# Two-layer trunk of windowed attention, gated convolution, dense and expert feed-forward

A Trainium2 kernel in raw Bass, and a series of changes to it. Each change is traced through the code, then its result is given.

Each engine runs its own block and raw semaphores order them. The sync queue streams weights into `raw`, a ring of 6 slots; the scalar engine copies each slot into `w_part[0]`, the vector engine subtracts to get the remainder in `w_part[1]`, and the tensor engine multiplies by the pairs in `TERMS`. In each layer `front` does the norm, attention with sinks, and a depthwise convolution whose input `hpad` is copied in shifted form into `hrep` by DMAs and multiplied by the `wconv` that Pool builds. Layer 0 then runs the dense feed-forward; layer 1 routes tokens to experts, with `overflow_passes` for experts that exceed one tile. The eight PSUM banks of `ps` are shared by hand between the steps.

## The inputs

The reference program's inputs, by name, type and shape:

~~~text
x: float32 [1, 256, 1024]
attn_norm_g: float32 [2, 1024]
w_in: float32 [2, 1024, 1792]
q_norm_g: float32 [2, 64]
k_norm_g: float32 [2, 64]
sinks: float32 [2, 8]
conv_w: float32 [2, 31, 512]
conv_b: float32 [2, 512]
conv_ln_g: float32 [2, 512]
conv_ln_b: float32 [2, 512]
w_out: float32 [2, 1024, 1024]
ffn_norm_g: float32 [2, 1024]
dense_w_gate: float32 [1, 1024, 2816]
dense_w_up: float32 [1, 1024, 2816]
dense_w_down: float32 [1, 2816, 1024]
w_router: float32 [1, 1024, 8]
moe_w_gate: float32 [1, 8, 1024, 3584]
moe_w_up: float32 [1, 8, 1024, 3584]
moe_w_down: float32 [1, 8, 3584, 1024]
~~~

## The kernel

This version passes the check below. Parts that the changes do not touch are left out, as marked.

~~~python
from contextlib import ExitStack
import concourse.bass as bass
from concourse import mybir
F32 = mybir.dt.float32
F32R = mybir.dt.float32r
I32 = mybir.dt.int32
ALU = mybir.AluOpType
ACT = mybir.ActivationFunctionType
AX = mybir.AxisListType
P = 128
WINDOW = 128
RAW_RING = 6
PART_RING = 3
SLOT = 2048
TERMS = ((0, 0), (0, 1), (1, 0))
def hybrid_trunk(nc, x, attn_norm_g, w_in, q_norm_g, k_norm_g, sinks, conv_w, conv_b, conv_ln_g,
                 conv_ln_b, w_out, ffn_norm_g, dense_w_gate, dense_w_up, dense_w_down,
                 w_router, moe_w_gate, moe_w_up, moe_w_down, out):
    _, S, D = x.shape
    L, _, IN_W = w_in.shape
    HD = q_norm_g.shape[1]
    NH = sinks.shape[1]
    TAPS, CW = conv_w.shape[1], conv_w.shape[2]
    AW = NH * HD
    KVW = (IN_W - AW - 2 * CW) // 2
    NKV = KVW // HD
    DFF = dense_w_gate.shape[2]
    NE, EFF = moe_w_gate.shape[1], moe_w_gate.shape[3]
    NB = S // P
    KC = D // P
    CC = CW // P
    HP = NH // 2
    PAD = TAPS - 1
    QUAD = 32
    TG = (TAPS + 3) // 4
    CG = CW // QUAD
    REP = S + 4 * (TG - 1)
    T1_BANK = (0, 1, 4, 6)
    EPS = 1e-6
    assert NB == 2 and KC == 8 and CC == 4 and HD == 64 and NKV == 2 and NH == 8 and L == 2
    FRONT_SLOTS = 11
    DG = DFF // 256
    EG = EFF // 512
    S_FRONT = [0, FRONT_SLOTS + 3 * DG]
    S_DENSE = FRONT_SLOTS
    S_MOE = S_FRONT[1] + FRONT_SLOTS
    PAIR = 6 * 2 * EG
    S_OVER = S_MOE + NE * EG * 6
    OVER = 6 * EG
    def at(i, per, const):
        return const if i is None else i * per + const
    with ExitStack() as ctx:
        def sb(name, shape, dt=F32):
            return ctx.enter_context(nc.sbuf_tensor(name, shape, dt))
        def sem(name):
            return ctx.enter_context(nc.semaphore(name))
# ... lines 57 to 73 left out
        ones = sb("ones", [P, P])
        mean_w = sb("mean_w", [P, P])
        tri = sb("tri", [P, P])
        pcol = sb("pcol", [P, 3, L, CC])
        taps = sb("taps", [P, L, TG, CC, 4])
        mask = sb("mask", [P, QUAD])
        qkg = sb("qkg", [P, 2, L])
        sink_b = sb("sink_b", [P, L, NH])
        eps_t = sb("eps_t", [P, 1])
        ss = sb("ss", [P, 4, NB])
        rms = sb("rms", [P, 4, NB])
        rstd = sb("rstd", [P, 4, NB])
        qkss = sb("qkss", [P, NB * (NH + NKV)])
        qkr = sb("qkr", [P, NB * (NH + NKV)])
        mx = sb("mx", [P, NB, NH])
        psums = sb("psums", [P, NB, NH])
        pinv = sb("pinv", [P, NB, NH])
        wr = sb("wr", [P, KC, NE])
        iota_c = sb("iota_c", [P, P])
        base_e = sb("base_e", [P, NE])
        base_ei = sb("base_ei", [P, NE], I32)
        tri8 = sb("tri8", [P, NE, NE])
        lg = sb("lg", [P, NB, NE])
        cmp_a = sb("cmp_a", [P, NB, NE, NE])
        cmp_b = sb("cmp_b", [P, NB, NE, NE])
        rank = sb("rank", [P, NB, NE])
        selr = sb("selr", [P, 2, NB, NE])
        sel = sb("sel", [P, NB, NE])
        possel = sb("possel", [P, NB, NE])
        pos = sb("pos", [P, NB, NE])
        tmp8 = sb("tmp8", [P, 2, NB, NE])
        top_l = sb("top_l", [P, 2, NB])
        top_w = sb("top_w", [P, 2, NB])
        zt = sb("zt", [P, NB])
        den = sb("den", [P, NB])
        row_d = sb("row_d", [P, NE])
        row_f = sb("row_f", [P, 2, NB])
        row_i = sb("row_i", [P, 2, NB], I32)
        over_f = sb("over_f", [P, NE])
        over_i = sb("over_i", [P, NE], I32)
        before_i = sb("before_i", [P, NE + 1], I32)
        before_f = sb("before_f", [P, NE + 1])
        ps = ctx.enter_context(nc.psum_tensor("ps", [P, 8, 512], F32))
        MAX_OVER = (2 * S) // (P + 1)
        y_dram = nc.dram_tensor("y_slots", ((NE + MAX_OVER) * P, D), F32, kind="Internal").ap()
        zero_r = sb("zero_r", [P, P], F32R)
        CONST_LOADS = 16 * (3 + 4)
        DVE_CONSTS = 7
        GATHER_AT = 3
        h_flat = h_td[:, :, :].rearrange("p b d -> p (b d)")
        sig = h_flat[:, D:D + CC * S].rearrange("p (c t) -> p c t", c=CC)
        q_n = h_flat[:, 0:NB * AW].rearrange("p (b n) -> p b n", b=NB)
        q_sq = h_flat[:, D:D + NB * AW].rearrange("p (b n) -> p b n", b=NB)
        ln_sq = h_flat[:, 0:CC * S].rearrange("p (c t) -> p c t", c=CC)
        ln_sd = h_flat[:, D:D + S]
        ln_r = h_flat[:, D + S:D + 2 * S]
        k_sq = work_a[:, 0:NB * KVW].rearrange("p (b n) -> p b n", b=NB)
        kdup = work_a[:, 512:1024].rearrange("p (b g r d) -> p b g r d", b=NB, g=NKV, r=2)
        kT = work_a[:, 1024:1536].rearrange("p (g t) -> p g t", g=NKV)
        qT = work_a[:, 2048:3072].rearrange("p (j t) -> p j t", j=HP)
        hT = [hT_both[:, n * KC * S:(n + 1) * KC * S].rearrange("p (k t) -> p k t", k=KC) for n in range(2)]
        act_part = [act_both[:, n * 1024:(n + 1) * 1024].rearrange("p (u f) -> p u f", u=2) for n in range(2)]
        hrep = [t[:, 0:CG // 2 * REP].bitcast(F32).rearrange("p (c g s) -> p c g s", c=2, g=4) for t in (act_both, hT_both)]
        tap_rows = work_b[:, 0:L * P].rearrange("n (l m) -> n l m", l=L)
        VEC = 3 * L * CC
# ... lines 139 to 163 left out
        dve_consts = sem("dve_consts")
        prm_turned = sem("prm_turned")
        prm_ready = sem("prm_ready")
        sq_done = sem("sq_done")
        rms_done = sem("rms_done")
        rstd_done = sem("rstd_done")
        h_done = sem("h_done")
        h_turned = sem("h_turned")
        hT_high_done = sem("hT_high_done")
        hT_low_done = sem("hT_low_done")
        sig_done = sem("sig_done")
        glu_done = sem("glu_done")
        first_replicated = sem("first_replicated")
        second_replicated = [sem("second_replicated0"), sem("second_replicated1")]
        wconv_built = sem("wconv_built")
        conv_done = sem("conv_done")
        conv_copied = sem("conv_copied")
        qk_sq_done = sem("qk_sq_done")
        v_done = sem("v_done")
        qk_ss_done = sem("qk_ss_done")
        qk_rms_done = sem("qk_rms_done")
        qk_step = sem("qk_step")
        qk_turned = sem("qk_turned")
        qkT_done = sem("qkT_done")
        scored = sem("scored")
        biased = sem("biased")
# ... lines 190 to 241 left out
        VAL, GATE = AW + 2 * KVW, AW + 2 * KVW + CW
        def passes_in_all(eng):
            eng.wait_ge(over_ready, 1)
            return eng.value_load(before_i[0:1, NE:NE + 1], min_val=0, max_val=MAX_OVER)
        def overflow_passes(eng, n_passes, one_pass):
            with eng.If(n_passes > 0):
                with eng.Fori(0, NE) as e:
                    over = eng.value_load(over_i[0:1, bass.ds(e, 1)], min_val=0, max_val=1)
                    with eng.If(over > 0):
                        m = eng.value_load(before_i[0:1, bass.ds(e, 1)], min_val=0, max_val=MAX_OVER - 1)
                        one_pass(e, m)
                eng.sem_inc(passes_ended, 1)
        def head_place(h):
            return h % 2 * (NH // 2) + h // 2
        def raw_slot(s, k):
            return raw[:, s % RAW_RING, :].rearrange("p (k n) -> p k n", k=k)
        def part_slot(part, s, k):
            return w_part[part][:, s % PART_RING, :].rearrange("p (k n) -> p k n", k=k)
        def shifted_copy(half, j, g):
            return (hrep[half][QUAD * j:QUAD * (j + 1), :, g, :],
                    hpad[QUAD * g:QUAD * (g + 1), 2 * half:2 * half + 2, j:j + REP])
        block = ctx.enter_context(nc.Block())
        @block.sync
        def _(sp):
            def load(s, src, k, i=None, per=0):
                if s >= RAW_RING:
                    sp.wait_ge(w_low_done, at(i, per, s - RAW_RING + 1))
                if i is not None:
                    sp.sem_inc(slot_claimed, 1)
                sp.dma_start(raw_slot(s, k), src).then_inc(landed[s % RAW_RING], 16)
            def front(l):
                b = S_FRONT[l]
                for j in range(2):
                    load(b + j, w_in_v[l, :, 4 * j:4 * j + 4, 0:512], 4)
                if l == 0:
                    constants()
                load(b + 2, w_in_v[l, :, :, AW:AW + 2 * KVW], 8)
                for half in range(2):
                    for n, col in enumerate((VAL, GATE)):
                        load(b + 3 + 2 * half + n, w_in_v[l, :, :, col + half * CW // 2:col + (half + 1) * CW // 2], 8)
                for j in range(4):
                    load(b + 7 + j, w_out_v[l, :, 2 * j:2 * j + 2, :], 2)
            def replicate_first(l):
                sp.wait_ge(glu_done, 2 * l + 1)
                for j in range(4):
                    for g in range(4):
                        sp.dma_start(*shifted_copy(0, j, g)).then_inc(first_replicated, 16)
            def replicate_second(l):
                sp.wait_ge(glu_done, 2 * l + 2)
                for j in range(2):
                    for g in range(4):
                        sp.dma_start(*shifted_copy(1, j, g)).then_inc(second_replicated[0], 16)
            def dense_gate_up(s, col, i=None):
                load(s, dg_v[:, :, bass.ds(col, 256)], 8, i, 6)
                load(s + 1, du_v[:, :, bass.ds(col, 256)], 8, i, 6)
            def dense_down(s, row, i=None):
                load(s, dd_v[:, bass.ds(row, 2), :], 2, i, 6)
            def gate_up(s, e, g, i, per, half=(0, 1)):
                for n in half:
                    v = (eg_v, eu_v)[n]
                    for j in range(2):
                        load(s + 2 * n + j, v[e, :, 4 * j:4 * j + 4, 512 * g:512 * g + 512], 4, i, per)
            def down(s, e, g, i, per):
                for j in range(2):
                    load(s + j, ed_v[e, :, 4 * g + 2 * j:4 * g + 2 * j + 2, :], 2, i, per)
            def expert_steps(s, experts, following, i, per):
                groups = [(e, g) for e in experts for g in range(EG)]
                for n, (e, g) in enumerate(groups):
                    after = groups[n + 1] if n + 1 < len(groups) else following
                    if after is not None:
                        gate_up(s + 6 * n, *after, i, per)
                    down(s + 6 * n + (4 if after is not None else 0), e, g, i, per)
            def bcast(ap):
                return ap.partition_broadcast(P)
            def constants():
                for r, v in enumerate((conv_b, conv_ln_g, conv_ln_b)):
                    sp.dma_start(vec_rows[L * CC * r:L * CC * (r + 1), :], v.rearrange("l (c p) -> (l c) p", p=P)).then_inc(consts_loaded, 16)
                for r in range(2):
                    for n, g in enumerate((q_norm_g, k_norm_g)):
                        sp.dma_start(vec_rows[VEC + n * L:VEC + (n + 1) * L, r * HD:(r + 1) * HD], g).then_inc(consts_loaded, 16)
                for l in range(L):
                    sp.dma_start(sink_b[:, l, :], bcast(sinks[l])).then_inc(sinks_loaded, 16)
                sp.dma_start(wr[:, :, :], w_router.rearrange("o (k p) e -> p (o k) e", p=P)).then_inc(sinks_loaded, 16)
            sp.dma_start(xr[:, 0, :], x_v[:, 0, :]).then_inc(x_loaded[0], 16)
            sp.dma_start(gnorm[:, 0, :], bcast(attn_norm_g[0])).then_inc(gain_loaded[0], 16)
            sp.dma_start(xr[:, 1, :], x_v[:, 1, :]).then_inc(x_loaded[1], 16)
            front(0)
            replicate_first(0)
            dense_gate_up(S_DENSE, 0)
            replicate_second(0)
            with sp.Fori(0, (DG - 1) // 2) as i:
                for u in range(2):
                    dense_gate_up(S_DENSE + 2 + 3 * u, i * 512 + 256 * (u + 1), i)
                    dense_down(S_DENSE + 4 + 3 * u, i * 4 + 2 * u, i)
            dense_down(S_DENSE + 3 * DG - 1, 2 * (DG - 1))
            sp.wait_ge(h_done, 4)
            sp.dma_start(gnorm[:, 0, :], bcast(attn_norm_g[1])).then_inc(gain_loaded[0], 16)
            front(1)
            replicate_first(1)
            gate_up(S_MOE, 0, 0, None, 0, (0,))
            replicate_second(1)
            gate_up(S_MOE, 0, 0, None, 0, (1,))
            def one_pass(e, m):
                gate_up(S_OVER, e, 0, m, OVER)
                expert_steps(S_OVER + 4, (e,), None, m, OVER)
            with sp.Fori(0, NE // 2 - 1) as i:
                expert_steps(S_MOE + 4, (i * 2, i * 2 + 1), (i * 2 + 2, 0), i, PAIR)
            expert_steps(S_MOE + 4 + (NE // 2 - 1) * PAIR, (NE - 2, NE - 1), None, None, 0)
            overflow_passes(sp, passes_in_all(sp), one_pass)
            for t in range(NB):
                sp.wait_ge(combined, 2 * t + 2)
                sp.dma_start(out_v[:, t, :], xr[:, t, :]).then_inc(out_stored, 16)
            sp.wait_ge(out_stored, 16 * NB)
        @block.gpsimd
        def _(pool):
# ... lines 357 to 362 left out
            pool.memset(tri8[:, :, :], 1.0).then_inc(pool_consts, 1)
            pool.iota(iota_c[:, :].bitcast(I32), pattern=[[1, P]], base=0, channel_multiplier=0).then_inc(pool_consts, 1)
            pool.iota(base_ei[:, :], pattern=[[P, NE]], base=0, channel_multiplier=0).then_inc(pool_consts, 1)
            pool.iota(ndist[:, :].bitcast(I32), pattern=[[1, 2 * P]], base=-P, channel_multiplier=-1).then_inc(pool_consts, 1)
            pool.wait_ge(pool_consts, 5)
            pool.affine_select(out=tri[:, :], in_=tri[:, :], compare_op=ALU.is_ge, fill=0.0, base=-1,
                               pattern=[[1, P]], channel_multiplier=-1).then_inc(pool_consts, 1)
            pool.affine_select(out=tri8[:, :, :], in_=tri8[:, :, :], compare_op=ALU.is_ge, fill=0.0, base=-1,
                               pattern=[[1, NE], [-1, NE]], channel_multiplier=0).then_inc(pool_consts, 1)
            pool.tensor_copy(iota_c[:, :], iota_c[:, :].bitcast(I32)).then_inc(pool_consts, 1)
            pool.tensor_copy(base_e[:, :], base_ei[:, :]).then_inc(pool_consts, 1)
            pool.tensor_copy(ndist[:, :], ndist[:, :].bitcast(I32)).then_inc(pool_consts, 1)
            pool.wait_ge(pool_consts, 10)
            pool.affine_select(out=ndist[:, :], in_=ndist[:, :], compare_op=ALU.is_ge, fill=-1e30, base=P,
                               pattern=[[-1, 2 * P]], channel_multiplier=1).then_inc(pool_consts, 1)
            pool.wait_ge(pool_consts, 11)
            pool.affine_select(out=ndist[:, :], in_=ndist[:, :], compare_op=ALU.is_ge, fill=-1e30, base=WINDOW - 1 - P,
                               pattern=[[1, 2 * P]], channel_multiplier=-1).then_inc(pool_consts, 1)
            pool.wait_ge(dve_consts, DVE_CONSTS)
            for l in range(L):
                for i in range(TG):
                    n = min(4, TAPS - 4 * i)
                    pool.dma_start(tap_rows[CG * i:CG * (i + 1), l, 0:QUAD * n].rearrange("g (j c) -> g j c", j=n),
                                   conv_w[l, 4 * i:4 * i + n, :].rearrange("j (g c) -> g j c", c=QUAD)).then_inc(taps_loaded, 16)
            def conv(l):
                pool.wait_ge(h_done, 4 * l + 2)
                pool.wait_ge(prm_ready, 4)
                for c in range(CC):
                    if c == 2:
                        pool.wait_ge(glu_done, 2 * l + 2)
                        for j in range(2, 4):
                            for g in range(4):
                                pool.dma_start(*shifted_copy(1, j, g)).then_inc(second_replicated[1], 16)
                    if c > 1:
                        pool.wait_ge(conv_done, CC * l + c - 1)
                    pool.tensor_tensor(wconv[:, c % 2], mask[:, :].unsqueeze(1).unsqueeze(1).to_broadcast([P, TG, 4, QUAD]),
                                       taps[:, l, :, c, :].unsqueeze(3).to_broadcast([P, TG, 4, QUAD]), ALU.mult).then_inc(wconv_built, 1)
                pool.wait_ge(conv_done, CC * (l + 1))
                pool.dma_start(gnorm[:, 1, :], ffn_norm_g[l].partition_broadcast(P)).then_inc(gain_loaded[1], 16)
            conv(0)
            pool.wait_ge(cat_low_done, 4)
            pool.memset(cacc[:, :, :], 0.0).then_inc(pool_consts, 1)
            pool.wait_ge(pool_consts, 13)
            for m in range(MAX_OVER):
                pool.dma_start(y_dram[(NE + m) * P:(NE + m + 1) * P, :], cacc[:, :, :].rearrange("p c t -> p (c t)")).then_inc(zeros_stored, 16)
# ... lines 408 to 410 left out
            def store(m):
                pool.wait_ge(y_copied, m + 2)
                pool.dma_start(y_dram[bass.ds(m * P, P), :], y_sb).then_inc(y_stored, 16)
                pool.wait_ge(y_stored, (m + 1) * 16)
                pool.sem_inc(y_free, 1)
# ... lines 416 to 427 left out
        def _(act):
            def high(s, i=None, per=0):
                act.wait_ge(landed[s % RAW_RING], at(i, per // RAW_RING * 16, 16 * (s // RAW_RING + 1)))
                if s >= PART_RING:
                    act.wait_ge(w_used, at(i, per, s - PART_RING + 1))
                act.activation(w_part[0][:, s % PART_RING, :], raw[:, s % RAW_RING, :], ACT.Copy).then_inc(w_high_done, 1)
            def norm(q, slots, split=True):
                for b in range(NB):
# ... lines 436 to 440 left out
                    act.wait_ge(sq_done, 2 * q + b + 1)
                    act.activation(rms[:, q, b:b + 1], ss[:, q, b:b + 1], ACT.Sqrt, scale=1.0 / D, bias=eps_t[:, :]).then_inc(rms_done, 1)
                for j in range(KC // 2):
                    if j % 2 == 0 and j // 2 < len(slots):
# ... lines 445 to 447 left out
                    if split:
                        act.activation(hT[0][:, 2 * j:2 * j + 2, :], src, ACT.Copy).then_inc(hT_high_done, 1)
                    else:
                        act.activation(hT_plain[:, 2 * j:2 * j + 2, :], src, ACT.Copy).then_inc(hT_plain_done, 1)
            def conv_copy(l, c):
                act.wait_ge(conv_done, CC * l + c // 2 * 2 + 2)
                act.activation(cacc[:, c, :], ps[:, 2 + c // 2, c % 2 * S:(c % 2 + 1) * S], ACT.Identity, bias=pcol[:, 0, l, c:c + 1]).then_inc(conv_copied, 1)
            tables = [0]
            def load_table(function):
                tables[0] += 1
                act.activation(warm[:, tables[0] - 1:tables[0]], eps_t[:, :], function)
            def front(l):
# ... lines 460 to 471 left out
                act.activation(k_sq, kv[:, :, 0:KVW], ACT.Square).then_inc(qk_sq_done, 1)
                act.activation(v_sb[:, :, :], kv[:, :, KVW:2 * KVW], ACT.Copy).then_inc(v_done, 1)
                act.wait_ge(qk_ss_done, 2 * l + 2)
                act.activation(qkr[:, :], qkss[:, :], ACT.Sqrt, scale=1.0 / HD, bias=eps_t[:, :]).then_inc(qk_rms_done, 1)
                high(b + 5)
                load_table(ACT.Sigmoid)
                def gate(half):
                    act.wait_ge(w_used, b + 5 + 2 * half)
                    act.activation(sig[:, 2 * half:2 * half + 2, :], ps[:, 6 + half, :].rearrange("p (c t) -> p c t", c=2), ACT.Sigmoid).then_inc(sig_done, 1)
                gate(0)
                high(b + 6)
                act.wait_ge(qk_turned, 2 * l + 1)
                act.activation(kT[:, :, :], ps[:, 3, :].rearrange("p (g t) -> p g t", g=NKV), ACT.Copy, scale=qkg[:, 1, l:l + 1]).then_inc(qkT_done, 1)
                act.wait_ge(qk_turned, 2 * l + 2)
                act.activation(qT[:, :, :], ps[:, 0:2, :].rearrange("p a (j t) -> p (a j) t", j=2), ACT.Copy, scale=qkg[:, 0, l:l + 1]).then_inc(qkT_done, 1)
                high(b + 7)
                gate(1)
                load_table(ACT.Exp)
                high(b + 8)
                for t in range(NB):
                    act.wait_ge(max_done, NB * l + t + 1)
                    for h in range(NH):
                        act.activation(scores[t][:, h, :], scores[t][:, h, :], ACT.Exp, bias=mx[:, t, h:h + 1],
                                       accum_out=psums[:, t, h:h + 1]).then_inc(exp_done, 1)
                def turn_copied(m):
                    act.wait_ge(p_turned, 3 * l + m + 1)
                    bank = (0, 4, 6)[m]
                    act.activation(pT[:, m, :, :], ps[:, bank:bank + 2, :].rearrange("p a (h q) -> p (a h) q", h=4), ACT.Copy).then_inc(pT_done, 1)
                def attended(t):
                    act.wait_ge(pv_done, NB * l + t + 1)
                    act.activation(cat[0][:, 0:HP, t * P:(t + 1) * P], ps[:, t, :].rearrange("p (j q) -> p j q", j=HP), ACT.Copy).then_inc(cat_high_done, 1)
                if l:
                    act.wait_ge(zeros_stored, 16 * MAX_OVER)
                turn_copied(0)
                conv_copy(l, 0)
                conv_copy(l, 1)
                attended(0)
                high(b + 9)
                turn_copied(1)
                turn_copied(2)
                conv_copy(l, 2)
                conv_copy(l, 3)
                attended(1)
                load_table(ACT.Sqrt)
                act.wait_ge(ln_step, 2 * l + 1)
                act.activation(ln_sq, cacc[:, :, :], ACT.Square).then_inc(ln_sq_done, 1)
                act.wait_ge(ln_sum, 2 * l + 2)
                act.activation(ln_sd, ps[:, 3, 0:S], ACT.Sqrt, bias=eps_t[:, :]).then_inc(ln_sd_done, 1)
                high(b + 10)
                load_table(ACT.Silu)
                act.wait_ge(ln_step, 2 * l + 2)
                for c in range(CC):
                    act.activation(cacc[:, c, :], cacc[:, c, :], ACT.Silu, scale=pcol[:, 1, l, c:c + 1],
                                   bias=pcol[:, 2, l, c:c + 1]).then_inc(silu_c, 1)
                    if c % 2:
                        act.wait_ge(silu_c, CC * l + c + 1)
                        act.activation(cat[0][:, CC + c - 1:CC + c + 1, :], cacc[:, c - 1:c + 1, :], ACT.Copy).then_inc(cat_high_done, 1)
                load_table(ACT.Sqrt)
            def gather_high(i, per, e):
                for j in range(2):
                    act.wait_ge(gathered, at(i, 2 * per, 2 * e + j + 1))
                    act.activation(xg[0][:, 4 * j:4 * j + 4, e % 2, :], ps[:, (3, 6)[j], :].rearrange("p (k c) -> p k c", k=4), ACT.Copy).then_inc(xg_high_done, 1)
            def expert_steps(s, n, e, experts, following, i, pers):
                per_s, per_n, per_e = pers
                for k in range(experts * EG):
# ... lines 537 to 540 left out
                    act.wait_ge(act_turned, at(i, per_n, n + k + 1))
                    act.activation(act_part[0][:, k % 2, :], ps[:, 2, :], ACT.Copy).then_inc(act_high_done, 1)
                    if not last:
                        high(t + 3, i, per_s)
# ... lines 545 to 552 left out
                    if k % EG == EG - 1:
                        x_ = e + k // EG
                        act.wait_ge(w_used, at(i, per_s, t + (2 if last else 6)))
                        act.wait_ge(y_free, at(i, per_e, x_ + 1))
                        act.activation(y_sb, ps[:, 4:6, :].rearrange("p a n -> p (a n)"), ACT.Copy).then_inc(y_copied, 1)
            act.wait_ge(dve_consts, 1)
            act.sem_inc(y_copied, 1)
# ... lines 560 to 567 left out
            act.wait_ge(prod_done, 1)
            act.activation(act_part[0][:, 0, :], prod_t, ACT.Copy).then_inc(act_high_done, 1)
            high(b + 4)
            with act.Fori(0, (DG - 1) // 2) as i:
                for u in range(2):
# ... lines 573 to 577 left out
                    act.wait_ge(prod_done, at(i, 2, u + 2))
                    act.activation(act_part[0][:, 1 - u, :], prod_t, ACT.Copy).then_inc(act_high_done, 1)
                    high(t + 5, i, 6)
            front(1)
# ... lines 582 to 596 left out
            def one_pass(e, m):
                for j in range(3):
                    high(S_OVER + j, m, OVER)
                gather_high(m, 1, NE)
                high(S_OVER + 3, m, OVER)
                act.wait_ge(w_used, at(m, OVER, S_OVER + 2))
                act.activation(silu_t, ps[:, 0, :], ACT.Silu).then_inc(silu_done, 1)
                high(S_OVER + 4, m, OVER)
                high(S_OVER + 5, m, OVER)
                expert_steps(S_OVER + 4, NE * EG, NE, 1, False, m, (OVER, EG, 1))
            overflow_passes(act, n_passes, one_pass)
        @block.vector
        def _(dve):
            steps = [0]
            def link(ins):
                steps[0] += 1
                ins.then_inc(dve_step, 1)
                dve.wait_ge(dve_step, steps[0])
            def low(s, i=None, per=0):
                dve.wait_ge(w_high_done, at(i, per, s + 1))
                r, q = s % RAW_RING, s % PART_RING
                dve.tensor_tensor(w_part[1][:, q, :], raw[:, r, :], w_part[0][:, q, :], ALU.subtract).then_inc(w_low_done, 1)
            def norm(q, slots, split=True):
                if q > 0:
                    for b in range(NB):
# ... lines 622 to 625 left out
                        bank = 4 + 2 * b
                        dve.tensor_tensor(xr[:, b, :], xr[:, b, :], ps[:, bank:bank + 2, :].rearrange("p a n -> p (a n)"), ALU.add).then_inc(x_added, 1)
                for b in range(NB):
                    dve.wait_ge(rms_done, 2 * q + b + 1)
# ... lines 630 to 657 left out
            def normalise(l, t):
                n = P * (t + 1)
                dve.wait_ge(exp_done, NH * (NB * l + t + 1))
                link(dve.reciprocal(pinv[:, t, :], psums[:, t, :]))
                dve.tensor_tensor(scores[t][:, :, 0:n], scores[t][:, :, 0:n],
                                  pinv[:, t, :].unsqueeze(2).to_broadcast([P, NH, n]), ALU.mult).then_inc(probs_done, 1)
            def front(l):
                b = S_FRONT[l]
                if l == 0:
                    norm(0, (0, 1))
                    low(2)
                else:
                    norm(2, (b + 2,))
                low(b + 3)
                dve.wait_ge(qk_sq_done, 2 * l + 1)
                dve.tensor_reduce(qkss[:, 0:NB * NH], q_sq.rearrange("p b (h d) -> p (b h) d", d=HD), AX.X, ALU.add).then_inc(qk_ss_done, 1)
                low(b + 4)
                dve.wait_ge(qk_sq_done, 2 * l + 2)
                dve.tensor_reduce(qkss[:, NB * NH:], k_sq.rearrange("p b (h d) -> p (b h) d", d=HD), AX.X, ALU.add).then_inc(qk_ss_done, 1)
                dve.wait_ge(qk_rms_done, l + 1)
                link(dve.reciprocal(qkr[:, :], qkr[:, :]))
                kr = qkr[:, NB * NH:].rearrange("p (b g) -> p b g", b=NB).unsqueeze(3).to_broadcast([P, NB, NKV, HD])
                k_ps = ps[:, 2, :].rearrange("p (b m d) -> p b m d", b=NB, d=HD)[:, :, 0:NKV, :]
                for r in range(2):
                    dve.tensor_tensor(kdup[:, :, :, r, :], k_ps, kr, ALU.mult).then_inc(qk_ready, 1)
                q3 = q_n.rearrange("p b (h d) -> p (b h) d", d=HD)
                dve.tensor_tensor(q3, ps[:, 0:2, :].rearrange("p b (h d) -> p (b h) d", d=HD),
                                  qkr[:, 0:NB * NH].unsqueeze(2).to_broadcast([P, NB * NH, HD]), ALU.mult).then_inc(qk_ready, 1)
                if l == 0:
                    dve.wait_ge(prm_turned, 1)
                    dve.tensor_copy(taps[:, :, :, :, :].rearrange("p l i c g -> p (l i c g)"), ps[:, 3, 0:L * P]).then_inc(prm_ready, 1)
                    dve.tensor_copy(pcol[:, :, :, :].rearrange("p v l c -> p (v l c)"), ps[:, 3, L * P:L * P + VEC]).then_inc(prm_ready, 1)
                    dve.tensor_scalar(qkg[:, 0, :], ps[:, 3, L * P + VEC:L * P + VEC + L], HD ** -0.5, None, ALU.mult).then_inc(prm_ready, 1)
                    dve.tensor_copy(qkg[:, 1, :], ps[:, 3, L * P + VEC + L:L * P + VEC + 2 * L]).then_inc(prm_ready, 1)
                low(b + 5)
                def glu(half):
                    dve.wait_ge(sig_done, 2 * l + half + 1)
                    dve.tensor_tensor(hpad[:, 2 * half:2 * half + 2, PAD:PAD + S], ps[:, 4 + half, :].rearrange("p (c t) -> p c t", c=2),
                                      sig[:, 2 * half:2 * half + 2, :], ALU.mult).then_inc(glu_done, 1)
                glu(0)
                low(b + 6)
                if l == 0:
                    dve.wait_ge(sinks_loaded, 16 * 3)
                bias_and_max(l, 0)
                bias_and_max(l, 1)
                low(b + 7)
                glu(1)
                normalise(l, 0)
                low(b + 8)
                normalise(l, 1)
                low(b + 9)
                for t in range(NB):
                    dve.wait_ge(cat_high_done, 4 * l + t + 1)
                    dve.tensor_tensor(cat[1][:, 0:HP, t * P:(t + 1) * P], ps[:, t, :].rearrange("p (j q) -> p j q", j=HP),
                                      cat[0][:, 0:HP, t * P:(t + 1) * P], ALU.subtract).then_inc(cat_low_done, 1)
                dve.wait_ge(ln_sum, 2 * l + 1)
                dve.tensor_tensor(cacc[:, :, :], cacc[:, :, :], ps[:, 2, 0:S].unsqueeze(1).to_broadcast([P, CC, S]), ALU.subtract).then_inc(ln_step, 1)
                dve.wait_ge(ln_sd_done, l + 1)
                link(dve.reciprocal(ln_r, ln_sd))
                dve.tensor_tensor(cacc[:, :, :], cacc[:, :, :], ln_r.unsqueeze(1).to_broadcast([P, CC, S]), ALU.mult).then_inc(ln_step, 1)
                low(b + 10)
                for c in range(0, CC, 2):
                    dve.wait_ge(cat_high_done, 4 * l + 3 + c // 2)
                    dve.tensor_tensor(cat[1][:, CC + c:CC + c + 2, :], cacc[:, c:c + 2, :], cat[0][:, CC + c:CC + c + 2, :], ALU.subtract).then_inc(cat_low_done, 1)
            def route():
                dve.wait_ge(routed, 1)
# ... lines 724 to 768 left out
            def gather_low(i, per, e):
                for j in range(2):
                    dve.wait_ge(xg_high_done, at(i, 2 * per, 2 * e + j + 1))
                    dst = xg[1][:, 4 * j:4 * j + 4, e % 2, :]
                    dve.tensor_tensor(dst, ps[:, (3, 6)[j], :].rearrange("p (k c) -> p k c", k=4),
                                      xg[0][:, 4 * j:4 * j + 4, e % 2, :], ALU.subtract).then_inc(xg_low_done, 1)
            def expert_steps(s, n, e, experts, following, i, pers):
                per_s, per_n, per_e = pers
                for k in range(experts * EG):
# ... lines 778 to 794 left out
                    low(t + 7, i, per_s)
            dve.memset(eps_t[:, :], EPS).then_inc(dve_consts, 1)
            dve.memset(ones[:, :], 1.0).then_inc(dve_consts, 1)
            dve.memset(mean_w[:, :], 1.0 / CW).then_inc(dve_consts, 1)
            dve.memset(hpad[:, :, 0:PAD], 0.0).then_inc(dve_consts, 1)
            dve.memset(hpad[:, :, PAD + S:], 0.0).then_inc(dve_consts, 1)
            dve.memset(tap_rows[3 * QUAD:4 * QUAD, :, 3 * QUAD:4 * QUAD], 0.0).then_inc(dve_consts, 1)
            dve.memset(zero_r[:, :].bitcast(F32), 0.0).then_inc(dve_consts, 1)
            dve.wait_ge(ident_ready, 2)
            dve.tensor_reduce(mask[:, :], ident[:, :].rearrange("p (j c) -> p c j", c=QUAD), AX.X, ALU.add).then_inc(prm_ready, 1)
            front(0)
            b = S_DENSE
# ... lines 807 to 844 left out
            def one_pass(e, m):
                dve.tensor_scalar(pos[:, :, :], possel[:, :, :], -float(P), None, ALU.add).then_inc(shifted, 1)
                dve.wait_ge(shifted, m + 1)
                for b in range(NB):
                    dve.tensor_tensor(onehot[:, b], iota_c[:, :].unsqueeze(1).to_broadcast([P, NE, P]),
                                      pos[:, b, :].unsqueeze(2).to_broadcast([P, NE, P]), ALU.is_equal).then_inc(onehot_done, 1)
                for j in range(3):
                    low(S_OVER + j, m, OVER)
                gather_low(m, 1, NE)
                low(S_OVER + 3, m, OVER)
                low(S_OVER + 4, m, OVER)
                dve.wait_ge(w_used, at(m, OVER, S_OVER + 4))
                dve.wait_ge(silu_done, at(m, EG, DG + NE * EG + 1))
                dve.tensor_tensor(prod_t, ps[:, 1, :], silu_t, ALU.mult).then_inc(prod_done, 1)
                low(S_OVER + 5, m, OVER)
                expert_steps(S_OVER + 4, NE * EG, NE, 1, False, m, (OVER, EG, 1))
# ... lines 861 to 869 left out
        def _(pe):
            def mm(out_, lhsT, rhs, start, stop=False):
                return pe.matmul(out_, lhsT, rhs, start=start, stop=stop, skip_group_check=True)
# ... lines 873 to 879 left out
            def slot(s, k, i=None, per=0):
                pe.wait_ge(w_low_done, at(i, per, s + 1))
                return [part_slot(0, s, k), part_slot(1, s, k)]
            def order(last_slot):
                return [(0, 0), (0, 1), (1, 0), (1, 1)] if last_slot else [(0, 0), (1, 0), (0, 1), (1, 1)]
# ... lines 885 to 892 left out
            def front(l):
# ... lines 894 to 909 left out
                if l == 0:
# ... lines 911 to 914 left out
                    pe.transpose(ps[:, 3, L * P:L * P + VEC + 2 * L], vec_rows, ident[0:VEC + 2 * L, 0:VEC + 2 * L]).then_inc(prm_turned, 1)
                def channels(half, m):
                    w = slot(b + 3 + 2 * half + m, 8)
                    for c in range(2):
                        o = ps[:, 4 + 2 * m + half, c * S:(c + 1) * S]
                        for k in range(KC):
                            last = terms(o, hT, (slice(None), k, slice(None)), w, (slice(None), k, slice(c * P, (c + 1) * P)),
                                         k == 0 and c == 0, k == KC - 1, weights_move=False)
                    last.then_inc(w_used, 1)
# ... lines 924 to 933 left out
                for t in range(NB):
                    for j in range(HP):
                        last = pe.transpose(ps[:, j // 2, (j % 2) * S + t * P:(j % 2) * S + (t + 1) * P], q_n[:, t, j * P:(j + 1) * P], ident[:, :])
                last.then_inc(qk_turned, 1)
# ... lines 938 to 940 left out
                for t in range(NB):
                    n = P * (t + 1)
                    per_bank = 512 // n
                    if t:
                        pe.wait_ge(glu_done, 2 * l + 1)
                    for h in range(NH):
                        r, m = h % 2, head_place(h)
                        o = ps[:, T1_BANK[m // per_bank] if t else 2 + m // per_bank, (m % per_bank) * n:(m % per_bank + 1) * n]
                        last = mm(o, qT[r * HD:(r + 1) * HD, h // 2, t * P:(t + 1) * P], kT[r * HD:(r + 1) * HD, h // (NH // NKV), 0:n], True, True)
                    last.then_inc(scored, 1)
                channels(1, 1)
                def conv_chunk(c):
                    if c == 0:
                        pe.wait_ge(first_replicated, 16 * 16 * (l + 1))
                    if c == 2:
                        for half in second_replicated:
                            pe.wait_ge(half, 16 * 8 * (l + 1))
                    pe.wait_ge(wconv_built, CC * l + c + 1)
                    for i in range(TG):
                        for g in range(4):
                            last = mm(ps[QUAD * g:QUAD * (g + 1), 2 + c // 2, c % 2 * S:(c % 2 + 1) * S], wconv[:, c % 2, i, g, :],
                                      hrep[c // 2][:, c % 2, g, 4 * i:4 * i + S], i == 0, i == TG - 1)
                    last.then_inc(conv_done, 1)
                def turn_probs(m):
                    t, kb, bank = ((0, 0, 0), (1, 0, 4), (1, 1, 6))[m]
                    pe.wait_ge(probs_done, NB * l + t + 1)
                    for h in range(NH):
                        last = pe.transpose(ps[:, bank + h // 4, (h % 4) * P:(h % 4 + 1) * P], scores[t][:, h, kb * P:(kb + 1) * P], ident[:, :])
                    last.then_inc(p_turned, 1)
                def attend(t):
# ... lines 971 to 1012 left out
            def dense_gate_up(s, u, i=None):
                for m in range(2):
                    w = slot(s + m, 8, i, 6)
                    for f in range(2):
                        for k in range(KC):
                            last = terms(ps[:, 2 * u + m, f * S:(f + 1) * S], hT, (slice(None), k, slice(None)), w, (slice(None), k, slice(f * P, (f + 1) * P)),
                                         f == 0 and k == 0, k == KC - 1, weights_move=False)
                    last.then_inc(w_used, 1)
# ... lines 1021 to 1037 left out
            def gate_up(s, r, i, per):
                for m in range(2):
                    for j in range(2):
                        w = slot(s + 2 * m + j, 4, i, per)
                        for k in range(4):
                            last = terms(ps[:, m, :], xg, (slice(None), 4 * j + k, r, slice(None)), w, (slice(None), k, slice(None)),
                                         j == 0 and k == 0, j == 1 and k == 3)
                        last.then_inc(w_used, 1)
            def turn_act():
                for f in range(4):
                    last = pe.transpose(ps[:, 2, f * P:(f + 1) * P], prod_t[:, f * P:(f + 1) * P], ident[:, :])
                last.then_inc(act_turned, 1)
# ... lines 1050 to 1119 left out
            def one_pass(e, m):
                pe.wait_ge(onehot_done, at(m, 2, 6))
                gather(m, 1, NE, e)
                pe.wait_ge(silu_done, at(m, EG, DG + NE * EG))
                pe.wait_ge(prod_done, at(m, EG, DG + NE * EG))
                pe.wait_ge(xg_low_done, at(m, 2, 2 * (NE + 1)))
                gate_up(S_OVER, 0, m, OVER)
                pe.wait_ge(prod_done, at(m, EG, DG + NE * EG + 1))
                turn_act()
                expert_steps(S_OVER + 4, NE * EG, NE, 1, False, m, (OVER, EG, 1), None)
            overflow_passes(pe, n_passes, one_pass)
_INS = ["x", "attn_norm_g", "w_in", "q_norm_g", "k_norm_g", "sinks", "conv_w", "conv_b", "conv_ln_g", "conv_ln_b", "w_out",
        "ffn_norm_g", "dense_w_gate", "dense_w_up", "dense_w_down", "w_router", "moe_w_gate", "moe_w_up", "moe_w_down"]
def kernel(**inputs):
# ... lines 1134 to 1138 left out
    for name in _INS:
        a = np.ascontiguousarray(inputs[name])
        arrays[f"in_{name}"] = a
        args.append(nc.dram_tensor(f"in_{name}", a.shape, mybir.dt.from_np(a.dtype), kind="ExternalInput").ap())
    args.append(nc.dram_tensor("out", inputs["x"].shape, F32, kind="ExternalOutput").ap())
# ... lines 1144 to 1147 left out
~~~

## The check

Each version is built for the chip and then run in the instruction-level simulator with its race detector on. The run must end, and the outputs must be finite and agree with the reference within bounds. A version can fail by a data race (a PSUM bank conflict among them), a semaphore race, a deadlock, NaN or inf, wrong values, a read of memory that it has not written, or a refusal by the build. The simulator fills memory that was never written with NaN and refuses most reads of bytes that still belong to an earlier tile.

## Change 1, to the kernel above

~~~diff
--- before.py
+++ after.py
@@ -495,28 +495,28 @@
                                        accum_out=psums[:, t, h:h + 1]).then_inc(exp_done, 1)
                 def turn_copied(m):
                     act.wait_ge(p_turned, 3 * l + m + 1)
-                    bank = (0, 4, 6)[m]
+                    bank = (2, 0, 6)[m]
                     act.activation(pT[:, m, :, :], ps[:, bank:bank + 2, :].rearrange("p a (h q) -> p (a h) q", h=4), ACT.Copy).then_inc(pT_done, 1)
                 def attended(t):
                     act.wait_ge(pv_done, NB * l + t + 1)
-                    act.activation(cat[0][:, 0:HP, t * P:(t + 1) * P], ps[:, t, :].rearrange("p (j q) -> p j q", j=HP), ACT.Copy).then_inc(cat_high_done, 1)
+                    act.activation(cat[0][:, 0:HP, t * P:(t + 1) * P], ps[:, 2 + t, :].rearrange("p (j q) -> p j q", j=HP), ACT.Copy).then_inc(cat_high_done, 1)
                 if l:
                     act.wait_ge(zeros_stored, 16 * MAX_OVER)
-                turn_copied(0)
                 conv_copy(l, 0)
                 conv_copy(l, 1)
+                turn_copied(0)
+                conv_copy(l, 2)
+                high(b + 9)
                 attended(0)
-                high(b + 9)
+                conv_copy(l, 3)
                 turn_copied(1)
                 turn_copied(2)
-                conv_copy(l, 2)
-                conv_copy(l, 3)
                 attended(1)
                 load_table(ACT.Sqrt)
                 act.wait_ge(ln_step, 2 * l + 1)
                 act.activation(ln_sq, cacc[:, :, :], ACT.Square).then_inc(ln_sq_done, 1)
                 act.wait_ge(ln_sum, 2 * l + 2)
-                act.activation(ln_sd, ps[:, 3, 0:S], ACT.Sqrt, bias=eps_t[:, :]).then_inc(ln_sd_done, 1)
+                act.activation(ln_sd, ps[:, 5, 0:S], ACT.Sqrt, bias=eps_t[:, :]).then_inc(ln_sd_done, 1)
                 high(b + 10)
                 load_table(ACT.Silu)
                 act.wait_ge(ln_step, 2 * l + 2)
~~~

The change gives `turn_copied`, `attended` and the `ln_sd` activation on the scalar engine other PSUM banks to read, and reorders the `conv_copy`, `turn_copied`, `attended` and `high` calls. Two things are to be checked: whether each bank these activations read is the one the tensor engine fills before `p_turned`, `pv_done` or `ln_sum` rises, and whether the new order of waits can be met by the tensor engine's order of work.

On the tensor engine `turn_probs` takes its bank from `((0, 0, 0), (1, 0, 4), (1, 1, 6))[m]`, so in layer 0 `p_turned` at 1 says that banks 0 and 1 are filled. The scalar engine now takes `bank = (2, 0, 6)[m]`, and `turn_copied(0)` reads banks 2 and 3. `conv_chunk` writes bank `2 + c // 2`: chunks 0 and 1 go to bank 2, chunks 2 and 3 to bank 3.

The new order puts this read behind `conv_copy(l, 1)`, whose wait is `conv_done` at 2, so chunk 2 need not be over. In the other direction, chunk 2 waits in `conv_chunk` for `second_replicated` and `wconv_built`; the read raises `pT_done`, which is neither. No printed wait holds chunk 2 back until the read is over, so its matmul and the activation can meet in bank 3.

The Trainium skill's PSUM page states that the hardware does not arbitrate such a pair and reports a collision. The copy would also hold convolution sums in place of probabilities, but wrong values appear only when outputs are compared; the collision comes first.

Verdict: it fails with a data race.

Result: the version failed with a data race.

~~~text
PsumBankConflict: PSUM bank conflict (core 0): PE WRITE(ps) and the earlier Activation READ(ps) both use PSUM bank 3, partitions 0-31, and nothing orders them: the earlier instruction is Activation instruction #46 and engine PE is only synchronized with Activation instructions through #35. Two engines may not access one 2048-byte PSUM bank within the same 32-partition quadrant at the same time, reads included and whether or not their bytes overlap (here partitions 0-127 on Activation and 0-31 on PE): the bank is one single-ported RAM per partition and the hardware does not arbitrate. On trn2 the NEFF runs to completion and NRT reports TRAINIUM_NC_ERROR_TYPE_PSUM_COLLISION (NRT_EXEC_COMPLETED_WITH_ERR, code 1004), a colliding read can return corrupted data and a colliding Activation or DVE write is mostly dropped; measured for every pairing of a PE write, an Activation read or write and a DVE read or write in one block, clean across quadrants and across banks. Order the two with a semaphore wait, or put them on different banks. (neuron-cc's scheduler fences such pairs, in a pass concourse does not run; Tile serializes the accesses to each PSUM bank.)
[cut]
~~~

## Change 2, to the kernel above

~~~diff
--- before.py
+++ after.py
@@ -173,8 +173,7 @@
         hT_low_done = sem("hT_low_done")
         sig_done = sem("sig_done")
         glu_done = sem("glu_done")
-        first_replicated = sem("first_replicated")
-        second_replicated = [sem("second_replicated0"), sem("second_replicated1")]
+        replicated = [sem("replicated0"), sem("replicated1")]
         wconv_built = sem("wconv_built")
         conv_done = sem("conv_done")
         conv_copied = sem("conv_copied")
@@ -257,9 +256,6 @@
             return raw[:, s % RAW_RING, :].rearrange("p (k n) -> p k n", k=k)
         def part_slot(part, s, k):
             return w_part[part][:, s % PART_RING, :].rearrange("p (k n) -> p k n", k=k)
-        def shifted_copy(half, j, g):
-            return (hrep[half][QUAD * j:QUAD * (j + 1), :, g, :],
-                    hpad[QUAD * g:QUAD * (g + 1), 2 * half:2 * half + 2, j:j + REP])
         block = ctx.enter_context(nc.Block())
         @block.sync
         def _(sp):
@@ -281,16 +277,12 @@
                         load(b + 3 + 2 * half + n, w_in_v[l, :, :, col + half * CW // 2:col + (half + 1) * CW // 2], 8)
                 for j in range(4):
                     load(b + 7 + j, w_out_v[l, :, 2 * j:2 * j + 2, :], 2)
-            def replicate_first(l):
-                sp.wait_ge(glu_done, 2 * l + 1)
+            def replicate(l, half):
+                sp.wait_ge(glu_done, 2 * l + half + 1)
                 for j in range(4):
                     for g in range(4):
-                        sp.dma_start(*shifted_copy(0, j, g)).then_inc(first_replicated, 16)
-            def replicate_second(l):
-                sp.wait_ge(glu_done, 2 * l + 2)
-                for j in range(2):
-                    for g in range(4):
-                        sp.dma_start(*shifted_copy(1, j, g)).then_inc(second_replicated[0], 16)
+                        sp.dma_start(hrep[half][QUAD * j:QUAD * (j + 1), :, g, :],
+                                     hpad[QUAD * g:QUAD * (g + 1), 2 * half:2 * half + 2, j:j + REP]).then_inc(replicated[half], 16)
             def dense_gate_up(s, col, i=None):
                 load(s, dg_v[:, :, bass.ds(col, 256)], 8, i, 6)
                 load(s + 1, du_v[:, :, bass.ds(col, 256)], 8, i, 6)
@@ -326,9 +318,9 @@
             sp.dma_start(gnorm[:, 0, :], bcast(attn_norm_g[0])).then_inc(gain_loaded[0], 16)
             sp.dma_start(xr[:, 1, :], x_v[:, 1, :]).then_inc(x_loaded[1], 16)
             front(0)
-            replicate_first(0)
+            replicate(0, 0)
             dense_gate_up(S_DENSE, 0)
-            replicate_second(0)
+            replicate(0, 1)
             with sp.Fori(0, (DG - 1) // 2) as i:
                 for u in range(2):
                     dense_gate_up(S_DENSE + 2 + 3 * u, i * 512 + 256 * (u + 1), i)
@@ -337,9 +329,9 @@
             sp.wait_ge(h_done, 4)
             sp.dma_start(gnorm[:, 0, :], bcast(attn_norm_g[1])).then_inc(gain_loaded[0], 16)
             front(1)
-            replicate_first(1)
+            replicate(1, 0)
             gate_up(S_MOE, 0, 0, None, 0, (0,))
-            replicate_second(1)
+            replicate(1, 1)
             gate_up(S_MOE, 0, 0, None, 0, (1,))
             def one_pass(e, m):
                 gate_up(S_OVER, e, 0, m, OVER)
@@ -388,11 +380,6 @@
                 pool.wait_ge(h_done, 4 * l + 2)
                 pool.wait_ge(prm_ready, 4)
                 for c in range(CC):
-                    if c == 2:
-                        pool.wait_ge(glu_done, 2 * l + 2)
-                        for j in range(2, 4):
-                            for g in range(4):
-                                pool.dma_start(*shifted_copy(1, j, g)).then_inc(second_replicated[1], 16)
                     if c > 1:
                         pool.wait_ge(conv_done, CC * l + c - 1)
                     pool.tensor_tensor(wconv[:, c % 2], mask[:, :].unsqueeze(1).unsqueeze(1).to_broadcast([P, TG, 4, QUAD]),
@@ -950,11 +937,8 @@
                     last.then_inc(scored, 1)
                 channels(1, 1)
                 def conv_chunk(c):
-                    if c == 0:
-                        pe.wait_ge(first_replicated, 16 * 16 * (l + 1))
-                    if c == 2:
-                        for half in second_replicated:
-                            pe.wait_ge(half, 16 * 8 * (l + 1))
+                    if c % 2 == 0:
+                        pe.wait_ge(replicated[c // 2], 16 * 16 * (l + 1))
                     pe.wait_ge(wconv_built, CC * l + c + 1)
                     for i in range(TG):
                         for g in range(4):
~~~

The change issues all sixteen shifted copies of each half from the sync queue through `replicate`, and counts them on `replicated[half]` in place of three semaphores. Two things are to be checked: whether the wait in `conv_chunk` passes only when all sixteen copies of its half have landed, and whether the `glu_done` wait in `replicate` orders every copy after the writes of `hpad` and the last reads of what `hrep[half]` overlays.

`replicate` runs `j` and `g` over four values each: 16 copies of 16 increments, 256 per half and layer. `conv_chunk` waits on `replicated[c // 2]` for `16 * 16 * (l + 1)`, which is 256, then 512. Layer 1's copies need `glu_done` at 3 or more, hence `sig_done` 3 from `gate(0)` in the scalar engine's second `front`, behind `conv_copy(l, 3)` of layer 0 and its wait for `conv_done` 4. So during layer 0's waits only that half's own 16 copies can count, and 256 needs all of them in full.

`glu(half)` writes the two `hpad` groups that this half copies and raises `glu_done` to the awaited `2 * l + half + 1`. `hrep[1]` lies over `hT_both`: `glu(1)` follows `gate(1)`, which waits for `w_used` at b + 7, raised by `channels(1, 1)` after its reads of `hT`. `hrep[0]` lies over `act_both`: in layer 1 `gate(0)` waits for `w_used` at `S_FRONT[1]` + 5, past the last dense slot, `S_FRONT[1]` - 1. Both overlays are free when the copies start.

Verdict: it passes the check.

Result: the version passed the check.

## Change 3, on top of change 2

~~~diff
--- before.py
+++ after.py
@@ -173,7 +173,7 @@
         hT_low_done = sem("hT_low_done")
         sig_done = sem("sig_done")
         glu_done = sem("glu_done")
-        replicated = [sem("replicated0"), sem("replicated1")]
+        replicated = sem("replicated")
         wconv_built = sem("wconv_built")
         conv_done = sem("conv_done")
         conv_copied = sem("conv_copied")
@@ -282,7 +282,7 @@
                 for j in range(4):
                     for g in range(4):
                         sp.dma_start(hrep[half][QUAD * j:QUAD * (j + 1), :, g, :],
-                                     hpad[QUAD * g:QUAD * (g + 1), 2 * half:2 * half + 2, j:j + REP]).then_inc(replicated[half], 16)
+                                     hpad[QUAD * g:QUAD * (g + 1), 2 * half:2 * half + 2, j:j + REP]).then_inc(replicated, 16)
             def dense_gate_up(s, col, i=None):
                 load(s, dg_v[:, :, bass.ds(col, 256)], 8, i, 6)
                 load(s + 1, du_v[:, :, bass.ds(col, 256)], 8, i, 6)
@@ -938,7 +938,7 @@
                 channels(1, 1)
                 def conv_chunk(c):
                     if c % 2 == 0:
-                        pe.wait_ge(replicated[c // 2], 16 * 16 * (l + 1))
+                        pe.wait_ge(replicated, 16 * 16 * (2 * l + c // 2 + 1))
                     pe.wait_ge(wconv_built, CC * l + c + 1)
                     for i in range(TG):
                         for g in range(4):
~~~

The change replaces the two semaphores of `replicated` by one that the copies of both halves increment, and makes `conv_chunk` wait for a running total over halves and layers. Two things are to be checked: whether the total awaited at `c == 0` can be reached only when every copy into `hrep[0]` has landed, and whether the total awaited at `c == 2` covers every copy into `hrep[1]`.

Each copy adds 16, so the 16 copies of `replicate(0, 0)` account for 256 and those of `replicate(0, 1)` for 256 more, now on the same `replicated`. At `c == 0` in layer 0 the tensor engine waits for 256. The sync queue issues the second half's copies after the loads of `dense_gate_up(S_DENSE, 0)`, which wait for `w_low_done` 6 and 7, and after `glu_done` 2. That count comes from `glu(1)`, behind `gate(1)` and `channels(1, 1)`. None of these follows the tensor engine's wait or the landing of the first 16 copies.

The Trainium skill's DMA page states that completion is not FIFO per issuing engine. With one copy into `hrep[0]` unfinished, increments from copies into `hrep[1]` can make up the missing part of 256.

At `c == 2` the target is 512, all 32 copies, and layer 1's wait for `glu_done` 3, behind layer 0's `conv_copy(l, 3)`, so that total is exact. The wait at `c == 0` is not: `conv_chunk(0)` can multiply rows of `hrep[0]` not yet written, on a chip too.

Verdict: it fails with a semaphore race.

Result: the version failed with a semaphore race.

~~~text
SemaphoreRace: SP (I-103) increments semaphore 132:replicated from 256 to 272 and is not ordered after PE (I-4977)'s wait for it >= 256, which can be met by SP (I-82) (incremented it to 16), SP (I-83) (incremented it to 32), SP (I-84) (incremented it to 48), SP (I-85) (incremented it to 64), SP (I-86) (incremented it to 80), SP (I-87) (incremented it to 96), SP (I-88) (incremented it to 112), SP (I-89) (incremented it to 128), SP (I-90) (incremented it to 144), SP (I-91) (incremented it to 160), SP (I-92) (incremented it to 176), SP (I-93) (incremented it to 192), SP (I-94) (incremented it to 208), SP (I-95) (incremented it to 224), SP (I-96) (incremented it to 240), SP (I-97) (incremented it to 256) and also by SP (I-83) (incremented it to 32), SP (I-84) (incremented it to 48), SP (I-85) (incremented it to 64), SP (I-86) (incremented it to 80), SP (I-87) (incremented it to 96), SP (I-88) (incremented it to 112), SP (I-89) (incremented it to 128), SP (I-90) (incremented it to 144), SP (I-91) (incremented it to 160), SP (I-92) (incremented it to 176), SP (I-93) (incremented it to 192), SP (I-94) (incremented it to 208), SP (I-95) (incremented it to 224), SP (I-96) (incremented it to 240), SP (I-97) (incremented it to 256) and this update: on hardware the wait may pass after either [cut]
~~~
